# A change to a kernel

A Trainium2 kernel in Tile. Each change is traced through the code before it is run; then its result is given, and at the end why.

## The inputs

From the reference program:

~~~python
D_MODEL = 2048
BATCH = 1
SEQ = 512
DEPTH = 1
CHUNK = 64
D_SSM = D_MODEL
SSM_HEAD_DIM = 64
SSM_HEADS = D_SSM // SSM_HEAD_DIM
SSM_GROUPS = 8
HEADS_PER_GROUP = SSM_HEADS // SSM_GROUPS
D_STATE = 128
SSM_CONV = 4
D_XBC = D_SSM + 2 * SSM_GROUPS * D_STATE
NORM_GROUPS = 8
D_CONV = D_MODEL
CONV_GROUPS = 32
CONFORMER_KERNEL = 31
D_MIX = D_SSM + D_CONV
SPLITS = [D_SSM, D_SSM + D_XBC, D_SSM + D_XBC + SSM_HEADS,
          D_SSM + D_XBC + SSM_HEADS + D_CONV, D_SSM + D_XBC + SSM_HEADS + 2 * D_CONV]
D_IN = D_SSM + D_XBC + SSM_HEADS + 3 * D_CONV
EPS = 1e-5
kernel_name = "hybrid_ssd_conformer_conv_trunk"
_first_inputs = setup_inputs
_narrow_inputs = setup_inputs
~~~

The reference program's inputs, by name, type and shape:

~~~text
x: float32 [1, 512, 2048]
norm_w: float32 [1, 2048]
w_in: float32 [1, 2048, 12320]
ssm_conv_w: float32 [1, 4, 4096]
ssm_conv_b: float32 [1, 4096]
dt_bias: float32 [1, 32]
a_log: float32 [1, 32]
d_skip: float32 [1, 32]
ssm_norm_w: float32 [1, 2048]
conf_conv_w: float32 [1, 31, 2048]
conf_conv_b: float32 [1, 2048]
ln_w: float32 [1, 2048]
ln_b: float32 [1, 2048]
w_out: float32 [1, 4096, 2048]
final_norm_w: float32 [2048]
~~~

## The kernel

This version passes the check below. Parts that the changes do not touch are left out, as marked.

~~~python
# ... lines 1 to 7 stand in the diff
from concourse._compat import with_exitstack
F32 = mybir.dt.float32
F16 = mybir.dt.float16
BF16 = mybir.dt.bfloat16
I32 = mybir.dt.int32
AF = mybir.ActivationFunctionType
ALU = mybir.AluOpType
PSUM = bass.MemoryType.PSUM
DRAM = bass.MemoryType.DRAM
P = 128
S = 512
D = 2048
KT = D // P
TT = S // P
NH = 32
NG = 8
HG = NH // NG
GC = D // NG
KC = 31
EPS = 1e-5
PAIRS = (4, 2, 2, 2, 2, 2, 2, 0)
ITEM_NS, POST_NS, SLACK_NS = 10360.0, 1200.0, 1000.0
class Split:
    def __init__(self, hi, lo, inv):
        self.hi, self.lo, self.inv = hi, lo, inv
    def cols(self, a, b):
        return self.hi[:, a:b], self.lo[:, a:b]
class Vector:
    def __init__(self, nc):
        self.nc, self.ns = nc, 0.0
    def __getattr__(self, name):
        op = getattr(self.nc.vector, name)
        def call(out, *a, **k):
# ... lines 41 to 47 stand in the diff
    def __init__(self, ctx, tc, t, out):
        self.ctx, self.tc, self.nc, self.t, self.out = ctx, tc, tc.nc, t, out
        self.v = Vector(tc.nc)
        pool = self.pool
        self.const = pool("const", 1)
        self.raw = pool("raw", 3)
        self.wsp = pool("wsp", 3)
        self.big = pool("big", 1)
        self.mix = pool("mix", 1)
# ... lines 57 to 67 stand in the diff
        return self.tiny.tile([P, n], dtype, name=name)
    def th(self):
        return self.wk.tile([P, S], F32, name="th", bufs=3)
    def rsqrt(self, a, x, b):
        v = self.v
        v.tensor_single_scalar(b.bitcast(I32), x.bitcast(I32), 1, op=ALU.logical_shift_right)
        v.tensor_scalar(a.bitcast(I32), b.bitcast(I32), -1.0, float(0x5F3759DF), op0=ALU.mult, op1=ALU.add)
        for _ in range(3):
            v.scalar_tensor_tensor(b, a, -0.5, x, op0=ALU.mult, op1=ALU.mult)
# ... lines 77 to 103 stand in the diff
    def low(self, lo, x, sc, hi):
        self.v.scalar_tensor_tensor(lo, x, sc, hi, op0=ALU.mult, op1=ALU.subtract)
    def mm(self, out, pairs):
        n = len(pairs)
        for i, (l, r) in enumerate(pairs):
            for j, (a, b) in enumerate(((l[0], r[0]), (l[0], r[1]), (l[1], r[0]))):
                self.nc.tensor.matmul(out, a, b, start=(i == 0 and j == 0), stop=(i == n - 1 and j == 2))
    def ut(self, k, a=0, b=S):
        return self.u[0][:, k, a:b], self.u[1][:, k, a:b]
    def load(self, i):
        if i != self.n_loaded or i >= len(self.items):
            return
        self.n_loaded += 1
        it = self.items[i]
        it["raw"] = []
        for ap in it["w"]:
            w = self.raw.tile([P, 2048], F32, name="raw")[:, :ap.shape[1]]
            self.nc.sync.dma_start(w, ap)
            it["raw"].append(w)
    def squares(self, i):
# ... lines 124 to 142 stand in the diff
            for w, hi in zip(it["raw"], it["hi"]):
                self.nc.scalar.activation(hi, w, AF.Copy, scale=it["sc"])
    def lows(self, i):
        if i >= len(self.items):
            return
        it = self.items[i]
        it["parts"] = []
        for w, hi in zip(it["raw"], it["hi"]):
# ... lines 151 to 167 stand in the diff
                next(chain)
            except StopIteration:
                self.taps.remove(chain)
    def fill_to(self, ns):
        while self.taps and self.v.ns < ns:
            self.fill()
    def conv31(self, ct, gl, taps):
        v = self.v
        c = self.cc_tile(ct)
        self.nc.scalar.activation(c, gl, AF.Identity, scale=taps[:, KC - 1:KC], bias=self.conf_b[:, ct:ct + 1])
        yield
        for d in range(1, KC):
            v.scalar_tensor_tensor(c[:, d:], gl[:, :S - d], taps[:, KC - 1 - d:KC - d], c[:, d:],
                                   op0=ALU.mult, op1=ALU.add)
# ... lines 182 to 212 stand in the diff
                                pattern=[[1, P]], channel_multiplier=-1)
        self.mask = c.tile([P, P], F32, name="mask")
# ... lines 215 to 299 stand in the diff
        yield
    def head_tables(self, it):
        nc, c, v = self.nc, self.const, self.v
        sh = [P, TT, NH]
        bc = lambda row: row.unsqueeze(1).broadcast_to(sh)
        flat = lambda x: x.rearrange("p t h -> p (t h)")
# ... lines 306 to 333 stand in the diff
        v.tensor_copy(flat(self.cum), got[0][:, 0:P])
        v.tensor_copy(flat(tot), got[0][:, P:2 * P])
        self.dth, self.dcd, self.expa, self.dtot = T("dth"), T("dcd"), T("expa"), T("dtot")
        v.tensor_tensor(raw, tot, self.cum, op=ALU.subtract)
        nc.scalar.activation(raw, raw, AF.Exp)
# ... lines 339 to 348 stand in the diff
            v.tensor_scalar_mul(h, w, 0.5)
            self.half_ln.append(h)
        def turn():
            pt = self.ps.tile([P, S], F32, name="ps")
            for i in range(TT):
                nc.tensor.transpose(pt[:NH, i * P:(i + 1) * P], self.cum[:, i, :], self.ident)
# ... lines 355 to 368 stand in the diff
            for d in (1, 2, 3):
                v.scalar_tensor_tensor(acc[:, d:], ps[:, :S - d], taps[:, 3 - d:4 - d], acc[:, d:],
                                       op0=ALU.mult, op1=ALU.add)
                if d < 3:
                    self.fill(1)
            yield
            th = self.th()
            nc.scalar.activation(th, acc, AF.Tanh, scale=0.5)
            yield
            v.scalar_tensor_tensor(acc, th, 1.0, acc, op0=ALU.add, op1=ALU.mult)
            self.group[name] = acc
# ... lines 380 to 386 stand in the diff
            self.nc.scalar.activation(ths[j], it["ps"][j], AF.Tanh, scale=hz)
        yield
        yield
        for j in range(2):
            self.v.scalar_tensor_tensor(z[:, 2 * j:2 * j + 2, :].rearrange("p t c -> p (t c)"), ths[j], 1.0,
                                        it["ps"][j], op0=ALU.add, op1=ALU.mult)
# ... lines 393 to 407 stand in the diff
            return
            yield
        return take
    def ssd(self, g):
        nc, wk, v, gr = self.nc, self.wk, self.v, self.group
        x0, x1, bT, cT = gr["x0"], gr["x1"], gr["bT"], gr["cT"]
        hs = slice(g * HG, (g + 1) * HG)
        y = wk.tile([P, TT, GC], F32, name="y")
        ss = self.small("yss", TT)
        v4 = lambda ap: ap.rearrange("p (h c) -> p h c", h=HG)
        hb = lambda tab: tab.unsqueeze(2).broadcast_to([P, HG, GC // HG])
        cs = lambda c: slice(c * P, (c + 1) * P)
        st = {}
        def rows(c):
            r = wk.tile([P, HG, P], F32, name="cumb", bufs=1)
            nc.sync.dma_start(r, self.cum_rows[hs, cs(c)].partition_broadcast(P))
            st["rows"] = r
        def first(c):
            pt = self.ps.tile([P, S], F32, name="ps")
            nc.tensor.transpose(pt[:, 0:P], x0[:, cs(c)], self.ident)
            nc.tensor.transpose(pt[:, P:2 * P], x1[:, cs(c)], self.ident)
            if c < TT - 1:
# ... lines 430 to 436 left out
                v.scalar_tensor_tensor(m[:, h, :], st["rows"][:, h, :], self.cum[:, c, hh:hh + 1], self.mask,
                                       op0=ALU.subtract, op1=ALU.min)
# ... lines 439 to 453 left out
            st["py"] = py = self.ps.tile([P, S], F32, name="ps")
# ... lines 455 to 462 left out
        def after_second(c):
# ... lines 464 to 473 left out
            if c > 0:
                yo = wk.tile([P, GC], F32, name="yo")
                v.tensor_tensor(v4(yo), v4(py[:, GC:]), hb(self.expa[:, c, hs]), op=ALU.mult)
                v.tensor_tensor(yc, yc, py[:, :GC], op=ALU.add)
                v.tensor_tensor(yc, yc, yo, op=ALU.add)
            else:
                v.tensor_tensor(yc, yc, py[:, :GC], op=ALU.add)
            z, hz = gr["z"]
            v.scalar_tensor_tensor(yc, yc, hz, z[:, c, :], op0=ALU.mult, op1=ALU.mult)
            junk = wk.tile([P, GC], F32, name="yo").bitcast(BF16)
            nc.scalar.activation(junk[:, :GC], yc, AF.Square, accum_out=ss[:, c:c + 1])
        rows(0)
        yield lambda: first(0)
        for c in range(TT):
# ... lines 488 to 490 left out
            def both(c=c):
                second(c)
                if c < TT - 1:
                    first(c + 1)
            yield both
        after_second(TT - 1)
        ms = self.small("yms", TT)
        v.tensor_scalar(ms, ss, 1.0 / GC, EPS, op0=ALU.mult, op1=ALU.add)
# ... lines 499 to 504 stand in the diff
                ps = self.ps.tile([P, S], F32, name="ps")
                for c in range(TT):
                    nc.tensor.transpose(ps[:, cs(c)], y[:, c, j * P:(j + 1) * P], self.ident)
                st["out"].append(ps)
        yield turn
        for j, ps in enumerate(st["out"]):
            kt = g * 2 + j
            m = self.mixed[kt // 4]
# ... lines 513 to 544 stand in the diff
            nc.scalar.activation(lv, c, AF.Identity, scale=self.ln_w[:, ct:ct + 1], bias=self.ln_b[:, ct:ct + 1])
            nc.scalar.activation(tv, c, AF.Tanh, scale=self.half_ln[0][:, ct:ct + 1],
                                 bias=self.half_ln[1][:, ct:ct + 1])
            v.scalar_tensor_tensor(tg, tg, 1.0, it["ps"], op0=ALU.add, op1=ALU.mult)
            yield
# ... lines 550 to 558 stand in the diff
        if p == 0:
            hi = wk.tile([P, 4 * S], F16, name="z")
            lo = wk.tile([P, 4 * S], F16, name="y")
# ... lines 562 to 573 stand in the diff
                self.start_output()
# ... lines 575 to 589 stand in the diff
        self.acc = [self.big.tile([P, 2, D], F32, name=f"big{i}") for i in range(2)]
        for i in range(TT):
            nc.sync.dma_start(self.row(i), self.t["x"][i * P:(i + 1) * P, :])
        self.oss = self.const.tile([P, TT, 4], F32, name="oss")
    def row(self, i):
        return self.acc[i // 2][:, i % 2, :]
    def take_out(self, d, p):
# ... lines 597 to 604 stand in the diff
            for i in range(TT):
                row = self.row(i)[:, ds]
                v.scalar_tensor_tensor(row, it["ps"][i], sc, row, op0=ALU.mult, op1=ALU.add)
                if p == 7:
                    junk = self.wk.tile([P, GC], F32, name="yo").bitcast(BF16)
                    nc.scalar.activation(junk, row, AF.Square, accum_out=self.oss[:, i, d:d + 1])
                if p == 7 and d == 3:
                    self.finish(i)
            if d > 0 and p == 0:
                for i in range(TT):
                    row = self.row(i)[:, (d - 1) * S:d * S]
                    v.tensor_tensor(row, row, self.fw[:, (d - 1) * S:d * S], op=ALU.mult)
            if d == 3 and p == 0:
                self.part = self.const.tile([P, TT], F32, name="part")
                v.tensor_tensor(self.part, self.oss[:, :, 0], self.oss[:, :, 1], op=ALU.add)
                v.tensor_tensor(self.part, self.part, self.oss[:, :, 2], op=ALU.add)
                v.tensor_scalar(self.part, self.part, 1.0 / D, EPS, op0=ALU.mult, op1=ALU.add)
            return
            yield
# ... lines 624 to 630 stand in the diff
        nc.scalar.activation(row[:, :2 * S], row[:, :2 * S], AF.Copy, scale=r)
        nc.scalar.dma_start(out[:, :2 * S], row[:, :2 * S])
        v.scalar_tensor_tensor(row[:, 3 * S:], row[:, 3 * S:], r, self.fw[:, 3 * S:], op0=ALU.mult, op1=ALU.mult)
        v.tensor_scalar_mul(row[:, 2 * S:3 * S], row[:, 2 * S:3 * S], r)
        nc.sync.dma_start(out[:, 2 * S:], row[:, 2 * S:])
# ... lines 636 to 679 stand in the diff
            next(take, None)
            self.high(i + 1)
            next(take, None)
# ... lines 683 to 710 stand in the diff
            pass
@with_exitstack
def hybrid_trunk_kernel(ctx, tc, tensors, out):
    Kernel(ctx, tc, tensors, out).run()
def _layout(inp):
    a = {k: np.asarray(v) for k, v in inp.items()}
    c = np.ascontiguousarray
    w = a["w_in"][0].reshape(KT, P, -1)
    cols = lambda lo, n: w[:, :, lo:lo + n]
    def blocks(lo, n):
        b = cols(lo, n * P).reshape(KT, P, n, P)
        return b.transpose(2, 1, 0, 3).reshape(n, P, KT * P)
    lay = {"x": c(a["x"][0])}
    lay["w_blk"] = c(np.concatenate([blocks(2048, 32), blocks(6176, 48)], axis=0))
    z = cols(0, D).reshape(2, KT // 2, P, NG, GC)
    lay["w_z"] = c(z.transpose(3, 0, 2, 1, 4).reshape(NG, 2, P, 2048))
    lay["w_dt"] = c(cols(6144, NH).transpose(1, 0, 2).reshape(P, KT * NH))
    o = a["w_out"][0].reshape(8, 4, P, 4, S)
    lay["w_o"] = c(o.transpose(3, 0, 2, 1, 4).reshape(4, 8, P, 4 * S))
    chan = lambda v: c(v.reshape(-1, P).T)
    lay["norm_w"] = chan(a["norm_w"][0])
# ... lines 732 to 755 left out
~~~

## The check

Each version is built for the chip and then run in the instruction-level simulator with its race detector on. The run must end, and the outputs must be finite and agree with the reference within bounds. A version can fail by a data race, a semaphore race, a deadlock, NaN or inf, wrong values, a read of memory that it has not written, or a refusal by the build. The simulator fills memory that was never written with NaN and refuses most reads of bytes that still belong to an earlier tile. Tile gives a tile its slot at its first write; tiles of one tag take their slots in the order in which the code first writes them, while other ready work may be reordered; a deadlock over slots is found when the kernel is built. The race detector takes semaphore waits and drains, with what follows from them, as order. Queue order serves between TensorE's matmuls and transposes, except in the row-tile case below; on another engine it does not order a compute instruction's write after an earlier compute instruction's read, whatever the distance. It also counts as data races, when nothing orders them, two engines on one PSUM bank and 32-partition quadrant, reads included; two matmuls from different row tiles of one tiling mode into one bank and quadrant; and two Pool instructions in which different Q7 cores both read or both write the same 16 partitions, the cores being counted from each operand's start partition. A wait on an engine's compute instruction covers its earlier compute instructions. Most reads of SBUF or PSUM bytes last written under another tensor's name are refused, padding included.

## Change 1, to the kernel above

~~~diff
--- before.py
+++ after.py
@@ -1,7 +1,6 @@
 from contextlib import ExitStack
 import numpy as np
 import concourse.bass as bass
-import concourse.bass_isa as bass_isa
 import concourse.tile as tile
 from concourse import mybir
 from concourse.masks import make_identity
@@ -41,7 +40,7 @@
             n = 1
             for x in out.shape[1:]:
                 n *= x
-            self.ns += 110.0 + n * 1.05
+            self.ns += (110.0 if n > P else 200.0) + n * 1.05
             return op(out, *a, **k)
         return call
 class Kernel:
@@ -57,11 +56,12 @@
         self.ccp = pool("ccp", 4)
         self.wk = pool("wk", 1)
         self.tiny = pool("tiny", 4)
-        self.pp = pool("pp", 4, space=PSUM)
+        self.pp = pool("pp", 3, space=PSUM)
         self.ps = pool("ps", 3, space=PSUM)
         self.pst = pool("pst", 1, space=PSUM)
+        self.pk = pool("pk", 1, space=PSUM)
         self.dram = pool("dram", 1, space=DRAM)
-        self.posts, self.taps, self.turn, self.pe_later = [], [], 0, []
+        self.posts, self.taps, self.turn, self.pe_queue = [], [], 0, []
     def pool(self, name, bufs, **kw):
         return self.ctx.enter_context(self.tc.tile_pool(name=name, bufs=bufs, **kw))
     def small(self, name, n=1, dtype=F32):
@@ -77,27 +77,38 @@
             v.tensor_tensor(b, b, a, op=ALU.mult)
             v.scalar_tensor_tensor(a, b, 1.5, a, op0=ALU.add, op1=ALU.mult)
         return a
-    def rsqrt1(self, x):
+    def rsqrt_steps(self, x):
         v = self.v
         a, b, h = self.small("rs_a"), self.small("rs_b"), self.small("rs_h")
         v.tensor_single_scalar(b.bitcast(I32), x.bitcast(I32), 1, op=ALU.logical_shift_right)
         v.tensor_scalar_mul(h, x, -0.5)
+        yield
         v.tensor_scalar(a.bitcast(I32), b.bitcast(I32), -1.0, float(0x5F3759DF), op0=ALU.mult, op1=ALU.add)
         for _ in range(3):
+            yield
             v.tensor_scalar(b, a, a, h, op0=ALU.mult, op1=ALU.mult)
+            yield
             v.tensor_scalar(a, b, 1.5, a, op0=ALU.add, op1=ALU.mult)
+        yield
         return a
-    def peak(self, s):
-        m = self.small("sc_m")
-        self.nc.gpsimd.partition_all_reduce(m, s, P, bass_isa.ReduceOp.max)
-        self.nc.gpsimd.tensor_scalar_max(m, m, 2.0 ** -100)
-        return m
+    def rsqrt1(self, x):
+        steps = self.rsqrt_steps(x)
+        while True:
+            try:
+                next(steps)
+            except StopIteration as end:
+                return end.value
+    def total(self, sums):
+        ps = self.pk.tile([P, 1], F32, name="pk")
+        for i, x in enumerate(sums):
+            self.nc.tensor.matmul(ps, self.ones16, x.bitcast(BF16)[:, 1:2], start=(i == 0), stop=(i == len(sums) - 1))
+        return ps
     def scales(self, m, bound=0, keep=None):
         g = self.nc.gpsimd
         e = self.small("sc_e", 1, I32)
         self.v.tensor_scalar(e, m.bitcast(I32), 1, 0x7F800000, op0=ALU.logical_shift_right, op1=ALU.bitwise_and)
-        sc = self.small("sc_s", 1, I32)
-        g.tensor_scalar(sc, e, -1.0, float((205 - bound) << 23), op0=ALU.mult, op1=ALU.add)
+        sc = self.const.tile([P, 1], I32, name=keep + "_s") if keep else self.small("sc_s", 1, I32)
+        self.v.tensor_scalar(sc, e, -1.0, float((205 - bound) << 23), op0=ALU.mult, op1=ALU.add)
         inv = self.const.tile([P, 1], I32, name=keep) if keep else self.small("sc_i", 1, I32)
         g.tensor_scalar(inv, e, 1.0, float((49 + bound) << 23), op0=ALU.mult, op1=ALU.add)
         return sc.bitcast(F32), inv.bitcast(F32)
@@ -124,19 +135,21 @@
         if i >= len(self.items):
             return
         it = self.items[i]
-        it["hi"], total = [], None
+        it["hi"], it["sq"] = [], []
         for k, w in enumerate(it["raw"]):
             hi = self.wsp.tile([P, 2048], F16, name="w_h", bufs=4)[:, :w.shape[1]]
             s = self.small(f"sq{k}")
             self.nc.scalar.activation(hi.bitcast(BF16), w, AF.Square, accum_out=s)
-            if total is not None:
-                self.nc.gpsimd.tensor_tensor(s, s, total, op=ALU.add)
-            total = s
             it["hi"].append(hi)
-        it["peak"] = self.peak(total)
+            it["sq"].append(s)
+    def totals(self, i):
+        if i < len(self.items):
+            self.items[i]["total"] = self.total(self.items[i]["sq"])
     def scale(self, i):
         if i < len(self.items):
-            self.items[i]["sc"], self.items[i]["inv"] = self.scales(self.items[i]["peak"])
+            it = self.items[i]
+            it["sc"], it["inv"] = self.scales(it["total"])
+            it["undo"] = it["ready"](it)
     def high(self, i):
         if i < len(self.items):
             it = self.items[i]
@@ -151,17 +164,30 @@
             lo = self.wsp.tile([P, 2048], F16, name="w_l", bufs=3)[:, :w.shape[1]]
             self.low(lo, w, it["sc"], hi)
             it["parts"].append(Split(hi, lo, it["inv"]))
-    def inv_of(self, it, factor=None):
-        x = self.small("inv" if factor is None else f"inv{factor}")
-        if factor is None:
-            self.nc.gpsimd.tensor_tensor(x, it["inv"], self.u_inv, op=ALU.mult)
-        else:
+    def undo(self, *factors, name="inv"):
+        def ready(it):
+            got = []
+            for i, f in enumerate(factors):
+                x = self.small(f"{name}{i}")
+                self.nc.gpsimd.tensor_scalar(x, it["inv"], self.u_inv, f, op0=ALU.mult, op1=ALU.mult)
+                got.append(x)
+            return got
+        return ready
+    def undo_taps(self, taps, factor, name):
+        def ready(it):
+            x = self.small("inv_t")
             self.nc.gpsimd.tensor_scalar(x, it["inv"], self.u_inv, factor, op0=ALU.mult, op1=ALU.mult)
-        return x
+            w = taps()
+            t = self.wk.tile([P, w.shape[-1]], F32, name=name, bufs=4)
+            self.nc.gpsimd.tensor_scalar_mul(t, w, x)
+            return t
+        return ready
     def fill(self, n=1):
         for _ in range(n):
             if not self.taps:
                 return
+            if len(self.taps) == 1:
+                self.v.ns += 120.0
             chain = self.taps[self.turn % min(2, len(self.taps))]
             self.turn += 1
             try:
@@ -182,31 +208,22 @@
             if d < KC - 1:
                 yield
         self.n_conv += 1
-        first, last = self.n_conv == 1, self.n_conv == KT
-        self.pe_later.append(lambda: self.nc.tensor.matmul(self.lnps, self.ones, c, start=first, stop=last))
+        if self.n_conv == 1:
+            self.lnsum = self.wk.tile([P, S], F32, name="mu")
+            self.nc.gpsimd.tensor_copy(self.lnsum, c)
+        else:
+            self.nc.gpsimd.tensor_tensor(self.lnsum, self.lnsum, c, op=ALU.add)
     def cc_tile(self, ct):
         return self.cc[ct // 4][:, (ct % 4) * S:(ct % 4 + 1) * S]
     def constants(self):
         nc, t, c = self.nc, self.t, self.const
         self.ident = c.tile([P, P], F32, name="ident")
         make_identity(nc, self.ident)
-        def load(name, shape):
-            x = c.tile(shape, F32, name="c_" + name)
-            nc.gpsimd.dma_start(x, t[name])
-            return x
-        self.norm_w = load("norm_w", [P, KT])
-        self.snw = load("ssm_norm_w", [P, KT])
-        rows = c.tile([P, 3, NH], F32, name="rows")
-        nc.gpsimd.dma_start(rows, t["head_rows"].partition_broadcast(P))
-        self.dt_bias, self.a_log, self.d_skip = (rows[:, i, :] for i in range(3))
-        self.conf_w = load("conf_w", [P, KT, KC])
-        self.conf_b = load("conf_b", [P, KT])
-        self.conv4_w = load("conv4_w", [P, 32, 4])
-        self.conv4_b = load("conv4_b", [P, 32])
-        self.ln_w = load("ln_w", [P, KT])
-        self.ln_b = load("ln_b", [P, KT])
+        self.norm_w = self.constant("norm_w", [P, KT], nc.scalar)
         self.ones = c.tile([P, P], F32, name="ones")
         nc.gpsimd.memset(self.ones, 1.0)
+        self.ones16 = c.tile([P, P], BF16, name="ones16")
+        nc.vector.memset(self.ones16, 1.0)
         self.tri = self.wk.tile([P, GC], F32, name="xdt", bufs=2)[:, :P]
         nc.gpsimd.memset(self.tri, 1.0)
         nc.gpsimd.affine_select(out=self.tri, in_=self.tri, compare_op=ALU.is_ge, fill=0.0, base=0,
@@ -215,85 +232,158 @@
         nc.gpsimd.memset(self.mask, 0.0)
         nc.gpsimd.affine_select(out=self.mask, in_=self.mask, compare_op=ALU.is_ge, fill=-30000.0, base=0,
                                 pattern=[[1, P]], channel_multiplier=-1)
-    def norm_scales(self):
+    def constant(self, name, shape, eng):
+        x = self.const.tile(shape, F32, name="c_" + name)
+        eng.dma_start(x, self.t[name])
+        return x
+    def more_constants(self):
+        nc = self.nc
+        load = lambda name, shape: self.constant(name, shape, nc.gpsimd)
+        rows = self.const.tile([P, 3, NH], F32, name="rows")
+        nc.gpsimd.dma_start(rows, self.t["head_rows"].partition_broadcast(P))
+        self.dt_bias, self.a_log, self.d_skip = (rows[:, i, :] for i in range(3))
+        self.conf_w = load("conf_w", [P, KT, KC])
+        self.conf_b = load("conf_b", [P, KT])
+        self.conv4_w = load("conv4_w", [P, 32, 4])
+        self.conv4_b = load("conv4_b", [P, 32])
+        self.ln_w = load("ln_w", [P, KT])
+        self.ln_b = load("ln_b", [P, KT])
+        self.snw = load("ssm_norm_w", [P, KT])
+    def squares_of(self, w, name):
         c = self.const
-        j = c.tile([P, 2, KT], F32, name="sqj")
-        s = c.tile([P, 2], F32, name="sqs")
-        got = []
-        for i, (w, bound) in enumerate(((self.norm_w, 6), (self.snw, 4))):
-            self.nc.scalar.activation(j[:, i], w, AF.Square, accum_out=s[:, i:i + 1])
-            sc, inv = self.scales(self.peak(s[:, i:i + 1]), bound, f"inv_n{i}")
-            ws = c.tile([P, KT], F32, name=f"ws{i}")
-            self.v.tensor_scalar_mul(ws, w, sc)
-            got.append((ws, inv))
-        (self.norm_ws, self.u_inv), (self.snws, self.y_inv) = got
+        j, s = c.tile([P, KT], F32, name=name + "_j"), c.tile([P, 1], F32, name=name + "_q")
+        self.nc.scalar.activation(j, w, AF.Square, accum_out=s)
+        return s
+    def norm_scale(self, w, total, bound, name):
+        sc, inv = self.scales(total, bound, name)
+        ws = self.const.tile([P, KT], F32, name=name + "_w")
+        self.nc.gpsimd.tensor_scalar_mul(ws, w, sc)
+        return ws, inv
     def input_norm(self):
-        nc, v = self.nc, self.v
+        nc, v, H = self.nc, self.v, S // 2
         self.u = [self.big.tile([P, KT, S], F16, name=f"big{i}") for i in range(2)]
-        xs, rows, ss = [], [], self.const.tile([P, TT], F32, name="ss")
+        ss = self.const.tile([P, TT, 2], F32, name="ss")
         diag = self.wk.tile([P, TT, P], F32, name="m", bufs=2)
+        half = lambda q: slice(q * D // 2, (q + 1) * D // 2)
+        xs = []
+        self.load(0)
         for i in range(TT):
             x = self.ccp.tile([P, D], F32, name="cc")
-            for q, eng in enumerate((nc.sync, nc.scalar)):
-                eng.dma_start(x[:, q * 1024:(q + 1) * 1024], self.t["x"][i * P:(i + 1) * P, q * 1024:(q + 1) * 1024])
+            for q, eng in enumerate((nc.scalar, nc.sync)):
+                eng.dma_start(x[:, half(q)], self.t["x"][i * P:(i + 1) * P, half(q)])
             xs.append(x)
-            if i == 1:
-                self.load(0)
         self.load(1)
         self.load(2)
-        for i, x in enumerate(xs):
+        self.more_constants()
+        def squares(i, q):
             junk = self.mix.tile([P, D], F16, name="mixh0")
-            nc.scalar.activation(junk.bitcast(BF16), x, AF.Square, accum_out=ss[:, i:i + 1])
+            nc.scalar.activation(junk[:, half(q)].bitcast(BF16), xs[i][:, half(q)], AF.Square,
+                                 accum_out=ss[:, i, q:q + 1])
+        def rstd(i):
             ms = self.small("msq")
-            v.tensor_scalar(ms, ss[:, i:i + 1], 1.0 / D, EPS, op0=ALU.mult, op1=ALU.add)
-            v.tensor_scalar_mul(diag[:, i, :], self.ident, self.rsqrt1(ms))
-            rows.append((x, diag[:, i, :]))
-            if i == 0:
-                self.norm_scales()
-            if i == 1:
-                self.squares(0)
-            if i == 2:
-                self.scale(0)
-                self.high(0)
-                self.lows(0)
-        early = 7
-        banks = [(self.pp if k % 2 == 0 else self.ps).tile([P, S], F32, name="pp" if k % 2 == 0 else "ps")
-                 for k in range(early)]
-        def turn(ps, k, i):
-            x, dg = rows[i]
-            nc.tensor.matmul(ps[:, i * P:(i + 1) * P], x[:, k * P:(k + 1) * P], dg, start=True, stop=True)
-        for i in range(TT - 1):
-            for k in range(early):
-                turn(banks[k], k, i)
-        for k in range(KT):
-            if k < early:
-                ps = banks[k]
-                turn(ps, k, TT - 1)
-            else:
-                ps = (self.pp if k % 2 == 0 else self.ps).tile([P, S], F32, name="pp" if k % 2 == 0 else "ps")
-                for i in range(TT):
-                    turn(ps, k, i)
-            hi, lo = self.ut(k)
-            nc.scalar.activation(hi, ps, AF.Copy, scale=self.norm_ws[:, k:k + 1])
-            self.low(lo, ps, self.norm_ws[:, k:k + 1], hi)
-            if k == KT // 2:
+            v.tensor_tensor(ms, ss[:, i, 0:1], ss[:, i, 1:2], op=ALU.add)
+            yield
+            v.tensor_scalar(ms, ms, 1.0 / D, EPS, op0=ALU.mult, op1=ALU.add)
+            yield
+            r = yield from self.rsqrt_steps(ms)
+            v.tensor_scalar_mul(diag[:, i, :], self.ident, r)
+        pools = ((self.pp, "pp"), (self.ps, "ps"), (self.pp, "pp"), (self.ps, "ps"), (self.ps, "ps"),
+                 (self.pst, "pst"))
+        banks = [pool.tile([P, S], F32, name=name) for pool, name in pools]
+        room, steps = 2 * len(banks), 2 * KT
+        def place(n):
+            b, j = n % len(banks), n // len(banks) % 2
+            return banks[b][:, j * H:(j + 1) * H]
+        def turn(n, i):
+            h, k = divmod(n, KT)
+            nc.tensor.matmul(place(n)[:, i * P:(i + 1) * P], xs[2 * h + i][:, k * P:(k + 1) * P],
+                             diag[:, 2 * h + i, :], start=True, stop=True)
+        self.norm_squares = self.squares_of(self.norm_w, "nw")
+        total = self.total([self.norm_squares])
+        self.squares(0)
+        self.totals(0)
+        self.norm_ws, self.u_inv = self.norm_scale(self.norm_w, total, 6, "nw")
+        self.scale(0)
+        squares(0, 0)
+        squares(0, 1)
+        self.high(0)
+        squares(1, 0)
+        squares(1, 1)
+        for _ in rstd(0):
+            pass
+        for n in range(room):
+            turn(n, 0)
+        self.lows(0)
+        for _ in rstd(1):
+            pass
+        for n in range(room):
+            turn(n, 1)
+        squares(2, 0)
+        squares(2, 1)
+        it = self.items[0]
+        it["ps"] = self.pp.tile([P, S], F32, name="pp")
+        turned, chains = room, [rstd(2)]
+        for n in range(steps):
+            h, k = divmod(n, KT)
+            cols = slice(h * H, (h + 1) * H)
+            hi, lo = self.ut(k, h * H, (h + 1) * H)
+            nc.scalar.activation(hi, place(n), AF.Copy, scale=self.norm_ws[:, k:k + 1])
+            self.low(lo, place(n), self.norm_ws[:, k:k + 1], hi)
+            for _ in range(2):
+                for c in chains:
+                    next(c, None)
+            if n in (1, 3):
+                squares(3, n // 2)
+            if n == 3:
+                chains.append(rstd(3))
+            self.project_tile(it, k, h * H, (h + 1) * H)
+            for _ in range(2):
+                if turned < min(n + room + 1, steps) and (turned < KT or n >= 8):
+                    turn(turned, 0)
+                    turn(turned, 1)
+                    turned += 1
+            if n == 12:
                 self.squares(1)
+            if n == 14:
+                self.totals(1)
+            if n == 22:
+                self.scale(1)
+                self.high(1)
+                self.lows(1)
+                self.load(3)
+            if n == 24:
+                self.squares(2)
+            if n == 30:
+                self.totals(2)
+    def flush(self):
+        for go in self.pe_queue:
+            go()
+        self.pe_queue = []
+    def project_tile(self, it, k, lo=0, hi=S):
+        l, r = it["parts"][0].cols(k * P, (k + 1) * P), self.ut(k, lo, hi)
+        for j, (a, b) in enumerate(((l[0], r[0]), (l[1], r[0]), (l[0], r[1]))):
+            self.nc.tensor.matmul(it["ps"][:, lo:hi], a, b, start=(k == 0 and j == 0), stop=(k == KT - 1 and j == 2))
     def project(self, it):
         it["ps"] = self.pp.tile([P, S], F32, name="pp")
-        w = it["parts"][0]
-        self.mm(it["ps"], [(w.cols(k * P, (k + 1) * P), self.ut(k)) for k in range(KT)])
+        for k in range(KT):
+            self.project_tile(it, k)
+            if k == 3:
+                self.flush()
     def project_dt(self, it):
         it["ps"] = self.pp.tile([P, S], F32, name="pp")
         w = it["parts"][0]
         for i in range(TT):
             self.mm(it["ps"][:, i * NH:(i + 1) * NH],
                     [(self.ut(k, i * P, (i + 1) * P), w.cols(k * NH, (k + 1) * NH)) for k in range(KT)])
+        self.flush()
     def project_z(self, it):
         it["ps"] = [self.pp.tile([P, S], F32, name="pp") for _ in range(2)]
         for i in range(TT):
             self.mm(it["ps"][i // 2][:, (i % 2) * GC:(i % 2 + 1) * GC],
                     [(self.ut(k, i * P, (i + 1) * P), it["parts"][k // 8].cols((k % 8) * GC, (k % 8 + 1) * GC))
                      for k in range(KT)])
+            if i == 0:
+                self.flush()
     def take_dt(self, it):
         self.posts.append(self.head_tables(it))
         return
@@ -306,28 +396,33 @@
         room = self.wk.tile([P, 8, TT, NH], F32, name="z")
         raw, ex, q, w2, acc, dt, adt = (room[:, i] for i in range(7))
         psv = it["ps"][:, :TT * NH].rearrange("p (t h) -> p t h", t=TT)
-        v.scalar_tensor_tensor(raw, psv, self.inv_of(it), bc(self.dt_bias), op0=ALU.mult, op1=ALU.add)
+        v.scalar_tensor_tensor(raw, psv, it["undo"][0], bc(self.dt_bias), op0=ALU.mult, op1=ALU.add)
         nc.scalar.activation(ex, raw, AF.Abs)
         nc.scalar.activation(ex, ex, AF.Exp, scale=-1.0)
-        ea = self.wk.tile([P, NH], F32, name="ea")
+        got, ssq = [], self.squares_of(self.snw, "snw")
+        ea = self.a_log
         nc.scalar.activation(ea, self.a_log, AF.Exp)
         v.tensor_scalar_add(q, ex, 2.0)
         v.reciprocal(q, q)
         v.tensor_tensor(q, q, ex, op=ALU.mult)
         v.tensor_tensor(w2, q, q, op=ALU.mult)
         v.tensor_scalar(acc, w2, 2.0 / 19, 2.0 / 17, op0=ALU.mult, op1=ALU.add)
-        for k in (15, 13, 11, 9, 7, 5, 3, 1):
-            v.tensor_tensor(acc, acc, w2, op=ALU.mult)
-            v.tensor_scalar_add(acc, acc, 2.0 / k)
+        for ks in ((15, 13), (11, 9), (7, 5), (3, 1)):
+            yield
+            for k in ks:
+                v.tensor_tensor(acc, acc, w2, op=ALU.mult)
+                self.fill(1)
+                v.tensor_scalar_add(acc, acc, 2.0 / k)
+                self.fill(1)
         v.tensor_tensor(acc, acc, q, op=ALU.mult)
         v.scalar_tensor_tensor(dt, raw, 0.0, acc, op0=ALU.max, op1=ALU.add)
         v.scalar_tensor_tensor(adt, dt, -1.0, bc(ea), op0=ALU.mult, op1=ALU.mult)
-        got = []
         def sums():
             pc = self.ps.tile([P, S], F32, name="ps")
             nc.tensor.matmul(pc[:, 0:P], self.tri, flat(adt), start=True, stop=True)
             nc.tensor.matmul(pc[:, P:2 * P], self.ones, flat(adt), start=True, stop=True)
             got.append(pc)
+            got.append(self.total([ssq]))
         yield sums
         T = lambda name: c.tile(sh, F32, name=name)
         self.cum, tot = T("cum"), room[:, 7]
@@ -339,10 +434,13 @@
         nc.scalar.activation(ex, self.cum, AF.Exp)
         nc.scalar.activation(self.dtot, tot, AF.Exp)
         v.tensor_scalar_mul(self.dth, dt, 0.5)
-        self.dh = c.tile([P, NH], F32, name="dh")
+        self.dh = self.d_skip
         v.tensor_scalar_mul(self.dh, self.d_skip, 0.5)
         v.scalar_tensor_tensor(self.dcd, dt, 0.25, raw, op0=ALU.mult, op1=ALU.mult)
         v.tensor_scalar_mul(self.expa, ex, 0.5)
+        self.snws, self.y_inv = self.norm_scale(self.snw, got[1], 4, "snw")
+        for m in self.mixed[:4]:
+            m.inv = self.y_inv
         self.half_ln = []
         for w in (self.ln_w, self.ln_b):
             h = c.tile([P, KT], F32, name=f"half_ln{len(self.half_ln)}")
@@ -355,14 +453,13 @@
             got.append(pt)
         yield turn
         ct = self.th()[:NH]
-        v.tensor_copy(ct, got[1][:NH])
+        v.tensor_copy(ct, got[2][:NH])
         self.cum_rows = self.dram.tile([NH, S], F32, name="cum_rows")
         nc.sync.dma_start(self.cum_rows, ct)
     def conv4(self, name, ct):
         def take(it):
             nc, v, ps = self.nc, self.v, it["ps"]
-            taps = self.small("taps4", 4)
-            nc.gpsimd.tensor_scalar_mul(taps, self.conv4_w[:, ct, :], self.inv_of(it))
+            taps = it["undo"]
             acc = self.wk.tile([P, S], F32, name=name, bufs=2 if name[0] == "x" else 1)
             nc.scalar.activation(acc, ps, AF.Identity, scale=taps[:, 3:4], bias=self.conv4_b[:, ct:ct + 1])
             self.fill(1)
@@ -380,7 +477,7 @@
         return take
     def take_z(self, it):
         z = self.wk.tile([P, TT, GC], F32, name="z")
-        hz = self.inv_of(it, 0.5)
+        hz = it["undo"][0]
         ths = []
         for j in range(2):
             ths.append(self.th())
@@ -393,15 +490,14 @@
         self.group["z"] = (z, hz)
     def take_ca(self, it):
         self.gate = self.th()
-        self.nc.scalar.activation(self.gate, it["ps"], AF.Tanh, scale=self.inv_of(it, 0.5))
+        self.nc.scalar.activation(self.gate, it["ps"], AF.Tanh, scale=it["undo"][0])
         return
         yield
     def take_cv(self, ct):
         def take(it):
             if ct % 4 == 0:
                 self.cc.append(self.ccp.tile([P, 4 * S], F32, name="cc"))
-            taps = self.wk.tile([P, KC], F32, name="taps31", bufs=4)
-            self.nc.gpsimd.tensor_scalar_mul(taps, self.conf_w[:, ct, :], self.inv_of(it, 0.5))
+            taps = it["undo"]
             gl = self.wk.tile([P, S], F32, name="glu", bufs=4)
             self.v.scalar_tensor_tensor(gl, self.gate, 1.0, it["ps"], op0=ALU.add, op1=ALU.mult)
             self.taps.append(self.conv31(ct, gl, taps))
@@ -499,6 +595,7 @@
         r = self.rsqrt(self.small("rs4a", TT), ms, self.small("rs4b", TT))
         for c in range(TT):
             nc.scalar.activation(y[:, c, :], y[:, c, :], AF.Copy, scale=r[:, c:c + 1])
+        yield
         st["out"] = []
         def turn():
             for j in range(2):
@@ -513,32 +610,37 @@
             sl = slice((kt % 4) * S, (kt % 4 + 1) * S)
             nc.scalar.activation(m.hi[:, sl], ps, AF.Copy, scale=self.snws[:, kt:kt + 1])
             self.low(m.lo[:, sl], ps, self.snws[:, kt:kt + 1], m.hi[:, sl])
+        self.n_mixed += 1
     def layernorm_stats(self):
         nc, v = self.nc, self.v
+        ps = self.pst.tile([P, S], F32, name="pst")
+        yield lambda: nc.tensor.matmul(ps, self.ones, self.lnsum, start=True, stop=True)
         mu = self.wk.tile([P, S], F32, name="mu")
-        nc.scalar.activation(mu, self.lnps, AF.Copy, scale=1.0 / D)
-        vps = self.pst.tile([P, S], F32, name="pst")
+        nc.scalar.activation(mu, ps, AF.Copy, scale=1.0 / D)
+        acc = self.wk.tile([P, S], F32, name="glu", bufs=4)
         for q in range(4):
-            sqs = []
             for ct in range(4 * q, 4 * q + 4):
                 c = self.cc_tile(ct)
-                v.tensor_tensor(c, c, mu, op=ALU.subtract)
-                sq = self.wk.tile([P, S], F32, name="glu", bufs=4)
+                (nc.gpsimd if ct % 2 else v).tensor_tensor(c, c, mu, op=ALU.subtract)
+                sq = acc if ct == 0 else self.wk.tile([P, S], F32, name="glu", bufs=4)
                 nc.scalar.activation(sq, c, AF.Square)
-                sqs.append(sq)
-            def sums(q=q, sqs=sqs):
-                for j, sq in enumerate(sqs):
-                    nc.tensor.matmul(vps, self.ones, sq, start=(q == 0 and j == 0), stop=(q == 3 and j == 3))
-            yield sums
+                if ct > 0:
+                    nc.gpsimd.tensor_tensor(acc, acc, sq, op=ALU.add)
+            if q < 3:
+                yield
+        vps = self.pst.tile([P, S], F32, name="pst")
+        yield lambda: nc.tensor.matmul(vps, self.ones, acc, start=True, stop=True)
         ms = self.th()
         v.tensor_scalar(ms, vps, 1.0 / D, EPS, op0=ALU.mult, op1=ALU.add)
         self.rstd = self.rsqrt(self.wk.tile([P, S], F32, name="mu"), ms, self.th())
+        for ct in range(KT):
+            c = self.cc_tile(ct)
+            (nc.gpsimd if ct else v).tensor_tensor(c, c, self.rstd, op=ALU.mult)
     def take_cg(self, ct):
         def take(it):
             nc, v, wk = self.nc, self.v, self.wk
             c = self.cc_tile(ct)
-            hg, qg = self.inv_of(it, 0.5), self.inv_of(it, 0.25)
-            v.tensor_tensor(c, c, self.rstd, op=ALU.mult)
+            hg, qg = it["undo"]
             tg, tv = self.th(), self.th()
             nc.scalar.activation(tg, it["ps"], AF.Tanh, scale=hg)
             lv = wk.tile([P, S], F32, name="glu", bufs=4)
@@ -550,9 +652,19 @@
             yield
             v.scalar_tensor_tensor(lv, tv, 1.0, lv, op0=ALU.add, op1=ALU.mult)
             v.scalar_tensor_tensor(c, lv, qg, tg, op0=ALU.mult, op1=ALU.mult)
-            if ct % 4 == 3:
-                self.done.append(ct // 4)
+            self.posts.append(self.conv_squares(ct))
         return take
+    def conv_squares(self, ct):
+        p, j = divmod(ct, 4)
+        if j == 0:
+            self.conv_sums[p] = self.const.tile([P, 4], F32, name=f"conv_sums{p}")
+        junk = self.wk.tile([P, S], F32, name="glu", bufs=4).bitcast(BF16)[:, :S]
+        self.nc.scalar.activation(junk, self.cc_tile(ct), AF.Square, accum_out=self.conv_sums[p][:, j:j + 1])
+        if j == 3:
+            got = []
+            yield lambda: got.append(self.total([self.conv_sums[p][:, i:i + 1] for i in range(4)]))
+            self.conv_scales[p] = self.scales(got[0], 0, f"conv_{p}")
+            self.done.append(p)
     def split_conv(self):
         p = self.done.pop(0)
         nc, wk = self.nc, self.wk
@@ -562,12 +674,18 @@
         else:
             both = self.ccp.tile([P, 4 * S], F32, name="cc").bitcast(F16)
             hi, lo = both[:, :4 * S], both[:, 4 * S:]
-        s = self.small("sqc")
-        nc.scalar.activation(hi.bitcast(BF16), self.cc[p], AF.Square, accum_out=s)
-        sc, inv = self.scales(self.peak(s), 0, f"inv_c{p}")
+        sc, inv = self.conv_scales[p]
         nc.scalar.activation(hi, self.cc[p], AF.Copy, scale=sc)
         self.low(lo, self.cc[p], sc, hi)
         self.mixed[4 + p] = Split(hi, lo, inv)
+        return
+        yield
+    def undo_out(self, p):
+        def ready(it):
+            x = self.small("inv0")
+            self.nc.gpsimd.tensor_tensor(x, it["inv"], self.mixed[p].inv, op=ALU.mult)
+            return x
+        return ready
     def project_out(self, d, p):
         def go(it):
             if d == 0 and p == 0:
@@ -575,15 +693,16 @@
             m, w = self.mixed[p], it["parts"][0]
             it["ps"] = []
             for i in range(TT):
-                if p % 2 == 0:
-                    ps = self.pp.tile([P, S], F32, name="pp")
-                elif i < 3:
-                    ps = self.ps.tile([P, S], F32, name="ps")
+                if i == 3:
+                    ps = self.pst.tile([P, S], F32, name="pst")
                 else:
-                    ps = self.pst.tile([P, S], F32, name="pst")
+                    pool, name = ((self.pp, "pp"), (self.ps, "ps"))[p % 2]
+                    ps = pool.tile([P, S], F32, name=name)
                 self.mm(ps, [(m.cols(k * S + i * P, k * S + (i + 1) * P), w.cols(k * S, (k + 1) * S))
                              for k in range(4)])
                 it["ps"].append(ps)
+                if i == 0:
+                    self.flush()
         return go
     def start_output(self):
         nc = self.nc
@@ -597,8 +716,7 @@
         def take(it):
             nc, v = self.nc, self.v
             ds = slice(d * S, (d + 1) * S)
-            sc = self.small("osc")
-            nc.gpsimd.tensor_tensor(sc, it["inv"], self.mixed[p].inv, op=ALU.mult)
+            sc = it["undo"]
             if d == 0 and p == 7:
                 self.fw = self.ccp.tile([P, D], F32, name="cc")
                 nc.gpsimd.dma_start(self.fw, self.t["final_norm_w"].partition_broadcast(P))
@@ -624,7 +742,7 @@
         return take
     def finish(self, i):
         nc, v, row = self.nc, self.v, self.row(i)
-        ms = self.small("f_v")
+        ms = self.small("msq")
         v.tensor_scalar(ms, self.oss[:, i, 3:4], 1.0 / D, self.part[:, i:i + 1], op0=ALU.mult, op1=ALU.add)
         r = self.rsqrt1(ms)
         out = self.out[i * P:(i + 1) * P, :]
@@ -636,44 +754,46 @@
     def plan(self):
         t = self.t
         items = []
-        def add(w, pe, take, units=1, start=None):
-            items.append({"w": w, "pe": pe, "take": take, "units": units, "start": start})
+        def add(w, pe, take, ready, units=1, start=None):
+            items.append({"w": w, "pe": pe, "take": take, "ready": ready, "units": units, "start": start})
         blk = lambda i: [t["w_blk"][i]]
+        four = lambda i: self.undo_taps(lambda: self.conv4_w[:, i, :], 1.0, "taps4")
         ct0 = 0
         for g, pairs in enumerate(PAIRS):
             ct0 += pairs
             for ct in range(ct0 - pairs, ct0):
-                add(blk(48 + ct), self.project, self.take_ca)
+                add(blk(48 + ct), self.project, self.take_ca, self.undo(0.5))
                 if ct == 0:
-                    add([t["w_dt"]], self.project_dt, self.take_dt, 0.5)
-                add(blk(32 + ct), self.project, self.take_cv(ct))
-            add(blk(2 * g), self.project, self.conv4("x0", 2 * g))
-            add(blk(2 * g + 1), self.project, self.conv4("x1", 2 * g + 1))
-            add(blk(16 + g), self.project, self.conv4("bT", 16 + g))
-            add(blk(24 + g), self.project, self.conv4("cT", 24 + g))
-            add([t["w_z"][g, 0], t["w_z"][g, 1]], self.project_z, self.take_z, 2, lambda g=g: self.ssd(g))
+                    add([t["w_dt"]], self.project_dt, self.take_dt, self.undo(1.0), 0.5)
+                add(blk(32 + ct), self.project, self.take_cv(ct),
+                    self.undo_taps(lambda ct=ct: self.conf_w[:, ct, :], 0.5, "taps31"))
+            for name, i in (("x0", 2 * g), ("x1", 2 * g + 1), ("bT", 16 + g), ("cT", 24 + g)):
+                add(blk(i), self.project, self.conv4(name, i), four(i))
+            add([t["w_z"][g, 0], t["w_z"][g, 1]], self.project_z, self.take_z, self.undo(0.5, name="hz"), 2,
+                lambda g=g: self.ssd(g))
         for ct in range(KT):
-            add(blk(64 + ct), self.project, self.take_cg(ct))
+            add(blk(64 + ct), self.project, self.take_cg(ct), self.undo(0.5, 0.25))
         for d in range(4):
             for p in range(8):
-                add([t["w_o"][d, p]], self.project_out(d, p), self.take_out(d, p))
+                add([t["w_o"][d, p]], self.project_out(d, p), self.take_out(d, p), self.undo_out(p))
         self.items, self.n_loaded = items, 0
     def run(self):
         self.plan()
         self.group, self.cc, self.done, self.mixed = {}, [], [], [None] * 8
-        self.constants()
+        self.conv_sums, self.conv_scales, self.n_mixed = [None] * 4, [None] * 4, 0
         E = mybir.EngineType
         with self.tc.manual_schedule(engines={E.PE, E.DVE, E.Activation}):
             self.body()
     def body(self):
+        self.constants()
         self.input_norm()
         for i in range(4):
             self.mixed[i] = Split(self.mix.tile([P, 4 * S], F16, name=f"mixh{i}"),
-                                  self.mix.tile([P, 4 * S], F16, name=f"mixl{i}"), self.y_inv)
-        self.lnps = self.pst.tile([P, S], F32, name="pst")
-        take, stats, self.n_conv = iter(()), False, 0
-        clock = 0.0
-        for i, it in enumerate(self.items):
+                                  self.mix.tile([P, 4 * S], F16, name=f"mixl{i}"), None)
+        take, stats, self.n_conv = self.items[0]["take"](self.items[0]), False, 0
+        self.v.ns = 0.0
+        clock, starts, self.n_groups, self.rstd = 0.0, [], 0, None
+        for i, it in list(enumerate(self.items))[1:]:
             self.v.ns = max(self.v.ns, clock)
             clock += ITEM_NS * it["units"]
             self.scale(i + 1)
@@ -683,28 +803,29 @@
             self.lows(i + 1)
             for _ in take:
                 pass
+            self.squares(i + 2)
             self.load(i + 3)
             if it["start"]:
-                self.posts.append(it["start"]())
-            later, self.pe_later = self.pe_later, []
+                starts.append(it["start"])
+            if starts and (len(starts) + self.n_groups < NG or self.rstd is not None):
+                self.n_groups += 1
+                self.posts.append(starts.pop(0)())
+            if self.done and self.n_mixed == NG:
+                self.posts.append(self.split_conv())
+            it["pe"](it)
+            self.totals(i + 2)
             for post in list(self.posts):
                 self.fill(1)
-                got = next(post, None)
-                if got is None:
+                got = next(post, self)
+                if got is self:
                     self.posts.remove(post)
-                else:
-                    later.append(got)
+                elif got is not None:
+                    self.pe_queue.append(got)
                     clock += POST_NS
-            self.squares(i + 2)
-            if self.done and len(self.cc) == 4 and not self.posts:
-                self.split_conv()
             self.fill_to(clock - SLACK_NS)
-            if self.n_conv == KT and not self.pe_later and not stats:
+            if self.n_conv == KT and not stats:
                 stats = True
                 self.posts.append(self.layernorm_stats())
-            it["pe"](it)
-            for go in later:
-                go()
             take = it["take"](it)
             it.pop("raw", None)
         for _ in take:
~~~

### Trace

1. The hunks, in diff order.
- The `bass_isa` import goes, and `Vector.ns` charges more for small operations.
- PSUM pools become `pp` 3, `ps` 3, `pst` 1, `pk` 1; `pe_later` becomes `pe_queue`.
- `rsqrt_steps` is a generator version of the one-column rsqrt. `peak` is replaced by `total`, a bf16 matmul against `ones16` into `pk`.
- `scales` moves `sc` to the vector engine. `squares`, `totals` and `scale` split the old peak, and `ready` callbacks replace `inv_of`.
- conv31 sums into `lnsum` (tag `mu`) on Pool.
- Constants split into early and late loads; norm scales split in two.
- `input_norm` is rewritten around six banks, `place`, `turn`, `rstd` chains, and item 0 projected in halves.
- `project*` flush `pe_queue`; `head_tables` yields more, reuses `a_log` and `d_skip`, and sums `ssq`.
- conv4, take_z, take_ca and take_cv use `undo`; `ssd` gains a yield; `layernorm_stats`, `take_cg`, `conv_squares` and `split_conv` are reordered; `project_out` uses `pst` for i=3; `plan` and `body` follow.

2. PSUM room: 3+3+1+1 = 8 banks of 2 KiB, the whole 16 KiB per partition. In `input_norm`, `banks` takes pp, ps, pp, ps, ps, pst: two pp, three ps and one pst. `it["ps"]` takes the third pp, and totals use `pk`. No tag exceeds its slots.

3. Is `total` legal? `x.bitcast(BF16)[:, 1:2]` is the high half of one fp32, a truncated bf16. `ones16` is bf16, written by `nc.vector.memset`. The output is an fp32 PSUM column with start on the first matmul and stop on the last. `scales` reads it on the vector engine, which may read PSUM, and only `e` in SBUF reaches Pool. It closes there.

4. Can the single `pk` slot lock at the start? The trace has `total([norm_squares])`, then `totals(0)`, and only then `norm_scale`, the first tile's reader. The second matmul waits for that vector read. The read needs only the first matmul, already ahead on TensorE, so nothing circles. `totals(1)` at n=14 is read by `scale(1)` at n=22, and `totals(2)` at n=30 by `scale(2)` in the body's i=1 trip.

5. Who writes what item 0 reads? `load(0)` brings raw, `squares(0)` reads it, and `scale(0)` calls `undo(0.5)`, needing `self.u_inv`, assigned the line before. `high(0)` and `lows(0)` give `parts` before `project_tile`. Its `start` at k=0, j=0 for the second half clears the bits of the whole bank at n=16. By then the first half had its stop at n=15, and its data stay, as the Trainium skill's PSUM page states for bits versus data. That is sound.

6. `place(n)` maps n to bank n%6 and half n//6%2, so n and n+12 share bytes. The guard `turned < min(n + room + 1, steps)` allows at most turned = n+12, and n was read by `activation` and `low` earlier in the trip. Accesses to different halves of one bank belong to one tile, so Tile orders them. Reuse closes.

7. Now the inputs of `turn(n, i)`: it reads `xs[2*h+i]` and `diag[:, 2*h+i, :]`. For n < 16, h=0, so it reads diag 0 and 1. Both are written by exhausting `rstd(0)` and `rstd(1)` before their matmuls. For n ≥ 16, h=1, so it reads diag 2 and 3. When are those written?

8. Count the `next` calls one `rstd` needs. Its own yields number 2. In `rsqrt_steps` there is one after the shift and `h`, two in each of three rounds, and one at the end, making 8. That is 10 yields, so `v.tensor_scalar_mul(diag[:, i, :], self.ident, r)` runs on the 11th `next`. By hand:
- #1 tensor_tensor
- #2 ms
- #3 shift and h
- #4 a
- #5 b, #6 a, #7 b, #8 a, #9 b, #10 a
- #11 diag

9. Each trip gives every chain two calls. `rstd(2)` is present from n=0: #1 and #2 at n=0, #9 and #10 at n=4, #11 at n=5. So diag 2 is written at n=5.

`rstd(3)` is appended by `if n == 3: chains.append(rstd(3))`, which stands after the chain loop of that trip. Its first calls are at n=4 (#1, #2). Then come n=5 (#3, #4), n=6 (#5, #6), n=7 (#7, #8), n=8 (#9, #10), and n=9 (#11). So diag 3 is written at n=9.

10. When is diag 3 first read? `turned` starts at 12.
- n=0: 12 < 13 and 12 < 16, so turn 12; 13 < 13 fails.
- n=1: turn 13. n=2: turn 14. n=3: turn 15, turned = 16.
- n=4 to 7: `turned < KT` is 16 < 16, false, and `n >= 8` is false, so nothing.
- n=8: 16 < 21 and n ≥ 8, so `turn(16, 0)` and `turn(16, 1)`, then 17 likewise.

`turn(16, 1)` has h=1, k=0 and reads `xs[3]` with `diag[:, 3, :]`. That is issued in trip 8, but the writer is issued in trip 9.

11. Could another line or the scheduler save it? `diag` is one tile, `self.wk.tile([P, TT, P], F32, name="m", bufs=2)`, and no memset covers it; its only writer is the last line of `rstd`. Tile derives dependencies from program order, so a write traced after the read becomes a write-after-read and waits for the matmul. The manual schedule also keeps the PE and vector orders. It is the first tile of tag `m`, so its slot has no earlier contents either. Bytes of `diag[:, 3, :]` were never written when turns 16 and 17 read them, on every schedule. Those bytes hold the NaN fill.

12. Remaining places, briefly. `conf_w` and `conv4_w` are loaded in `more_constants` before any `ready` uses them. `lnsum` is read by a matmul before `mu` is first written under the same one-slot tag, and that write needs the matmul's result, so no cycle. In `head_tables`, `got` holds the cum bank, the total and then the transpose, so `got[1]` and `got[2]` match their uses. `mixed[:4]` receives its `inv` before output items read it. The middle of `ssd` is left out, but the added yield changes only when `turn` is queued.

13. Weighing: one certain fault, in the prologue, before any other candidate. Turns 16 and 17 read the fourth diagonal block one trip too soon. The likely report is a read of unwritten memory; the same event could instead surface as NaN after the matmul. The build should accept it, since the tile as a whole has been written. The forecast is a failure by an uninitialised read.

Verdict before the run: it reads memory that it has not written, or goes out of bounds (chance of passing: 4 in 100).

### Result

The version read memory that it had not written, or went out of bounds.

~~~text
RuntimeError: Attempt to read data for sbuf tensor m_117 (id: 15) accessed memory that's uninitialized
~~~

## Trying a fix

Steps 9 to 11 found this: `m_117` is likely `diag`, tag `m`, and the unwritten bytes are `diag[:, 3, :]`, read by `turn(16, 1)` at n=8. The repair must issue that read after the eleventh `next` of `rstd(3)`, at n=9; the `n >= 8` guard is the narrowest place.

~~~diff
--- before.py
+++ after.py
@@ -339,5 +339,5 @@
             self.project_tile(it, k, h * H, (h + 1) * H)
             for _ in range(2):
-                if turned < min(n + room + 1, steps) and (turned < KT or n >= 8):
+                if turned < min(n + room + 1, steps) and (turned < KT or n >= 9):
                     turn(turned, 0)
                     turn(turned, 1)
~~~

Turns 16 and 17 now follow the fourth diagonal write, since the chains advance earlier in trip 9. Two turns a trip bring `turned` to 26 after n=13, so column 16 is filled well before n=16, and the room guard still keeps overwritten halves behind their readers. No tile or bank is added. A later race or wrong value may have been hidden by the early stop, but the printed code shows none, so a pass is likelier. Chance of passing: 80 in 100.

The patched version passed the check.

The run confirms that issuing turns 16 and 17 from n=9 is enough for the check; the patched version was not run on a chip. The patch cures the fault: the fourth diagonal block is written before it is read. Only the guard differs and the report is gone, which bears out that `m_117` was `diag`. Turns 16 to 24 are each issued one trip later, and the rest of the change is kept. The code shows another place to mend: running `rstd(3)` to its end before the guard opens.

## Why change 1 failed

The rule that decides the case, that bytes must be written before a traced read of them, comes from the message and the check. Before change 1 the loop over `xs` wrote all the `diag` blocks ahead of the first turn, so no count of calls stood between writer and reader. A chip would be harmed too (not run): the code would multiply `x` by leftover SBUF bytes, spoiling `u`.

The trace in hindsight. Steps 8 to 10 decided it and hold: their counts of yields, calls and trips recount the same. Step 11 closed the escape through scheduling. The result settles the doubt left in step 13: the checker reported an uninitialised read, not a later NaN. Step 12 left the middle of `ssd` open because its lines are left out; no fault was claimed there, and the patched version leaves that part as it was and passes.

To carry over. When work is split into a generator advanced a fixed number of calls per loop trip, count its calls from the trip in which it is first advanced; here that is n=4, one trip after the append. Compare the trip of the write that the consumer needs with the trip in which a hand-set guard first lets the consumer through; if they are the same trip, compare their order inside it.
